# A change to a kernel

A Trainium2 kernel in Tile for eight cores. Each change is traced through the code before it is run; then its result is given, and at the end why.

## The reference

~~~python
import math
import jax, jax.numpy as jnp
from jax import lax
import numpy as np
D_MODEL = 1024
BATCH = 1
SEQ = 2048
DEPTH = 1
MIX_WIDTH = D_MODEL
CONV_WIDTH = MIX_WIDTH // 2
SSM_WIDTH = MIX_WIDTH - CONV_WIDTH
CONV_KERNEL = 31
SSM_GROUP = 16
SSM_GROUPS = SSM_WIDTH // SSM_GROUP
SSM_STATE = 64
IN_COLS = 2 * CONV_WIDTH + SSM_WIDTH
FFN_HIDDEN = ((8 * D_MODEL + 3 * 256 - 1) // (3 * 256)) * 256
DT_MIN = 1e-3
DT_MAX = 1e-1
NORM_EPS = 1e-6
kernel_name = "hybrid_conformer_s5_parallel_encoder"
def rms_norm(x, g):
    xf = x.astype(jnp.float32)
    y = xf * lax.rsqrt(jnp.mean(xf * xf, axis=-1, keepdims=True) + NORM_EPS)
    return (y * g.astype(jnp.float32)).astype(x.dtype)
def layer_norm(x, g, b):
    xf = x.astype(jnp.float32)
    mu = jnp.mean(xf, axis=-1, keepdims=True)
    var = jnp.mean(jnp.square(xf - mu), axis=-1, keepdims=True)
    y = (xf - mu) * lax.rsqrt(var + NORM_EPS)
    return (y * g.astype(jnp.float32) + b.astype(jnp.float32)).astype(x.dtype)
def depthwise_conv(h, w, b):
    c = h.shape[-1]
    y = lax.conv_general_dilated(
        h, w[:, None, :].astype(h.dtype), window_strides=(1,),
        padding=[(CONV_KERNEL // 2, CONV_KERNEL // 2)],
        dimension_numbers=("NWC", "WIO", "NWC"), feature_group_count=c)
    return y + b.astype(h.dtype)
def _linear_combine(e1, e2):
    a1, b1 = e1
    a2, b2 = e2
    return a2 * a1, a2 * b1 + b2
def s5_direction(u_c, a_re, a_im, log_dt, b_re, b_im, c_re, c_im, reverse):
    f32 = jnp.float32
    lam = lax.complex(a_re.astype(f32), a_im.astype(f32))
    dt = jnp.exp(log_dt.astype(f32))[:, None]
    a_bar = jnp.exp(lam * dt)
    b_bar = ((a_bar - 1.0) / lam)[:, :, None] * lax.complex(b_re.astype(f32), b_im.astype(f32))
    bu = jnp.einsum("blgh,gph->blgp", u_c, b_bar)
    a_seq = jnp.broadcast_to(a_bar, (1, u_c.shape[1]) + a_bar.shape)
    _, states = lax.associative_scan(_linear_combine, (a_seq, bu), reverse=reverse, axis=1)
    c_mat = lax.complex(c_re.astype(f32), c_im.astype(f32))
    return jnp.real(jnp.einsum("blgp,ghp->blgh", states, c_mat))
def s5_mixer(u, a_re, a_im, log_dt, b_re, b_im, c_re, c_im, d_skip, glu_w, glu_b):
    bsz, length, _ = u.shape
    uf = u.astype(jnp.float32).reshape(bsz, length, SSM_GROUPS, SSM_GROUP)
    u_c = uf.astype(jnp.complex64)
    y_fwd = s5_direction(u_c, a_re[0], a_im[0], log_dt[0], b_re[0], b_im[0], c_re[0], c_im[0], False)
    y_bwd = s5_direction(u_c, a_re[1], a_im[1], log_dt[1], b_re[1], b_im[1], c_re[1], c_im[1], True)
    y = (y_fwd + y_bwd).reshape(bsz, length, SSM_WIDTH) + d_skip.astype(jnp.float32) * uf.reshape(bsz, length, SSM_WIDTH)
    z = jax.nn.gelu(y)
    z = z * jax.nn.sigmoid(z @ glu_w.astype(jnp.float32) + glu_b.astype(jnp.float32))
    return z.astype(u.dtype)
def setup_float32(seed: int = 0) -> dict:
    key = jax.random.key(0)
    ks = jax.random.split(key, 24)
    f32 = jnp.float32
    L2 = (DEPTH, 2)
    def nrm(k, shape, scale):
        return jax.random.normal(k, shape, f32) * scale
    def gain(k, shape):
        return 1.0 + 0.05 * jax.random.normal(k, shape, f32)
    n_idx = jnp.arange(SSM_STATE, dtype=f32)
    a_im_base = jnp.broadcast_to(math.pi * n_idx, L2 + (SSM_GROUPS, SSM_STATE))
    return {
        "x": jax.random.normal(ks[0], (BATCH, SEQ, D_MODEL), f32),
        "mix_norm_pre": gain(ks[1], (DEPTH, D_MODEL)),
        "mix_norm_post": gain(ks[2], (DEPTH, D_MODEL)),
        "w_in": nrm(ks[3], (DEPTH, D_MODEL, IN_COLS), D_MODEL ** -0.5),
        "conv_dw_w": nrm(ks[4], (DEPTH, CONV_KERNEL, CONV_WIDTH), CONV_KERNEL ** -0.5),
        "conv_dw_b": nrm(ks[5], (DEPTH, CONV_WIDTH), 0.02),
        "conv_ln_g": gain(ks[6], (DEPTH, CONV_WIDTH)),
        "conv_ln_b": nrm(ks[7], (DEPTH, CONV_WIDTH), 0.02),
        "ssm_a_re": -0.5 + 0.01 * jax.random.normal(ks[8], L2 + (SSM_GROUPS, SSM_STATE), f32),
        "ssm_a_im": a_im_base + 0.01 * jax.random.normal(ks[9], L2 + (SSM_GROUPS, SSM_STATE), f32),
        "ssm_log_dt": jax.random.uniform(ks[10], L2 + (SSM_GROUPS,), f32, math.log(DT_MIN), math.log(DT_MAX)),
        "ssm_b_re": nrm(ks[11], L2 + (SSM_GROUPS, SSM_STATE, SSM_GROUP), (2 * SSM_GROUP) ** -0.5),
        "ssm_b_im": nrm(ks[12], L2 + (SSM_GROUPS, SSM_STATE, SSM_GROUP), (2 * SSM_GROUP) ** -0.5),
        "ssm_c_re": nrm(ks[13], L2 + (SSM_GROUPS, SSM_GROUP, SSM_STATE), (2 * SSM_STATE) ** -0.5),
        "ssm_c_im": nrm(ks[14], L2 + (SSM_GROUPS, SSM_GROUP, SSM_STATE), (2 * SSM_STATE) ** -0.5),
        "ssm_d": nrm(ks[15], (DEPTH, SSM_WIDTH), 1.0),
        "ssm_glu_w": nrm(ks[16], (DEPTH, SSM_WIDTH, SSM_WIDTH), SSM_WIDTH ** -0.5),
        "ssm_glu_b": nrm(ks[17], (DEPTH, SSM_WIDTH), 0.02),
        "w_out": nrm(ks[18], (DEPTH, MIX_WIDTH, D_MODEL), MIX_WIDTH ** -0.5),
        "ffn_norm_pre": gain(ks[19], (DEPTH, D_MODEL)),
        "ffn_norm_post": gain(ks[20], (DEPTH, D_MODEL)),
        "ffn_w_gate": nrm(ks[21], (DEPTH, D_MODEL, FFN_HIDDEN), D_MODEL ** -0.5),
        "ffn_w_up": nrm(ks[22], (DEPTH, D_MODEL, FFN_HIDDEN), D_MODEL ** -0.5),
        "ffn_w_down": nrm(ks[23], (DEPTH, FFN_HIDDEN, D_MODEL), FFN_HIDDEN ** -0.5),
    }
def reference_float32(x, mix_norm_pre, mix_norm_post, w_in, conv_dw_w, conv_dw_b, conv_ln_g, conv_ln_b,
              ssm_a_re, ssm_a_im, ssm_log_dt, ssm_b_re, ssm_b_im, ssm_c_re, ssm_c_im, ssm_d,
              ssm_glu_w, ssm_glu_b, w_out, ffn_norm_pre, ffn_norm_post, ffn_w_gate, ffn_w_up,
              ffn_w_down):
    for layer in range(DEPTH):
        h = rms_norm(x, mix_norm_pre[layer])
        proj = h @ w_in[layer]
        conv_val = proj[..., :CONV_WIDTH]
        conv_gate = proj[..., CONV_WIDTH:2 * CONV_WIDTH]
        u = proj[..., 2 * CONV_WIDTH:]
        c = conv_val * jax.nn.sigmoid(conv_gate)
        c = depthwise_conv(c, conv_dw_w[layer], conv_dw_b[layer])
        c = jax.nn.silu(layer_norm(c, conv_ln_g[layer], conv_ln_b[layer]))
        s = s5_mixer(u, ssm_a_re[layer], ssm_a_im[layer], ssm_log_dt[layer], ssm_b_re[layer],
                     ssm_b_im[layer], ssm_c_re[layer], ssm_c_im[layer], ssm_d[layer],
                     ssm_glu_w[layer], ssm_glu_b[layer])
        mixed = jnp.concatenate([c, s.astype(c.dtype)], axis=-1) @ w_out[layer]
        x = x + rms_norm(mixed, mix_norm_post[layer])
        h = rms_norm(x, ffn_norm_pre[layer])
        f = (jax.nn.silu(h @ ffn_w_gate[layer]) * (h @ ffn_w_up[layer])) @ ffn_w_down[layer]
        x = x + rms_norm(f, ffn_norm_post[layer])
    return x
_drawn_inputs = setup_float32
def setup_float32(seed=0):
    import zlib
    import numpy as np
    out = dict(_drawn_inputs(seed))
    spreads = {}
    factors = {'conv_ln_b': 4.017,
     'ssm_a_re': 200.0,
     'ssm_glu_b': 8.0,
     'ssm_a_im': 34.608,
     'ssm_log_dt': 37.296,
     'ssm_b_re': 48.248,
     'ssm_b_im': 48.28,
     'ssm_c_re': 47.488,
     'ssm_c_im': 48.432}
    for name, (base, spread) in spreads.items():
        noise = np.random.default_rng([zlib.crc32(name.encode()), seed]).standard_normal(out[name].shape)
        drawn = base * np.exp(spread * noise) if base else spread * noise
        out[name] = __import__('jax').numpy.asarray(drawn.astype(out[name].dtype))
    for name, factor in factors.items():
        out[name] = (out[name] * factor).astype(out[name].dtype)
    return out
def setup_inputs():
    return {k: jnp.asarray(v).astype(jnp.bfloat16) for k, v in setup_float32(0).items()}
def reference(**inputs):
    out = reference_float32(**{k: v.astype(jnp.float32) for k, v in inputs.items()})
    return jax.tree.map(lambda v: v.astype(jnp.bfloat16), out)
~~~

## The kernel

This version passes the check below. Parts that the changes do not touch are left out, as marked.

~~~python
import contextlib
import numpy as np
import ml_dtypes
import concourse.bass as bass
import concourse.tile as tile
from concourse import mybir
from concourse.libnrt import PhysicalAddress, get_dma_mask_from_physical, logical_to_physical_core_id
F32 = mybir.dt.float32
BF16 = mybir.dt.bfloat16
ALU = mybir.AluOpType
ACTF = mybir.ActivationFunctionType
NB = 2
T = 8 * NB
NC = 2048 // T
NK = T + 1 + NC
EPS = 1e-6
TWO_PI = 2.0 * np.pi
SIN_SCALE = 6.283185
MAGIC = 1.5 * 2.0 ** 23
def input_shard_spec():
    s8 = ("core_a", "core_b", "hbm")
    return {
        "conv_dw_w": (None, None, s8),
        "conv_dw_b": (None, s8),
    }
def kernel(tc, ins, outs):
    nc = tc.nc
    out = outs[0]
    PE, DVE, ACT, POOL = nc.tensor, nc.vector, nc.scalar, nc.gpsimd
    groups = [list(range(8))]
    ident_np = np.eye(128, dtype=np.float32)
    mask16_np = np.zeros((128, 16), np.float32)
    mask16_np[np.arange(128), np.arange(128) % 16] = 1.0
    shift_np = np.zeros((128, 352), np.float32)
    shift_np[np.arange(128), np.arange(128) + 112] = 1.0
    kk_np = np.tile(np.concatenate([np.arange(T + 1), T * np.arange(NC)]).astype(np.float32)[None], (128, 1))
    consts_np = np.concatenate([ident_np, mask16_np, shift_np, kk_np], axis=1).astype(ml_dtypes.bfloat16)
    NCON = consts_np.shape[1]
    consts_d = nc.inline_tensor(consts_np, name="consts_d")
    sync_dep = mybir.DependencyInfo(mybir.DependencyClass.Sync, mybir.DependencyReason.SCHED_ONLY)
    def after(load, inst):
        tc.add_manual_dep(load.ins, inst.ins.name, sync_dep, reason="keeps the DMA engines free for a send")
    with tc.sbuf_pool(name="sb", bufs=1) as sb, \
# ... lines 44 to 47 left out
        ea = early_stack.enter_context(tc.sbuf_pool(name="ea", bufs=1))
        def bank(dt=F32, cols=512):
            return psp.tile([128, cols], dt, name="ps", tag="ps")
        def slow(eng, out_, in_):
            return eng.dma_start(out=out_, in_=in_, allow_slow_non_contiguous=True)
        def chan_vec(name, n, behind=None):
            t_ = sb.tile([128, n], BF16, name="v_" + name)
            ld = slow(nc.sync, t_[:], ins[name][0].rearrange("(k p) -> p k", p=128))
            if behind is not None:
                after(ld, behind)
            return t_
        def chan_load(name, pat, behind):
            t_ = sb.tile([128, 4], BF16, name="v_" + name)
            after(slow(nc.sync, t_[:], ins[name][0].rearrange(pat, c=4)), behind)
            return t_
        QO, QN = 16, 56
        T0 = ea.tile([16, QN + 8, 4], BF16, name="T0")
        POOL.memset(T0[:], 0.0)
        pid = nc.sync.partition_id()
        mine = bass.ds(pid, 1)
        pid_g = POOL.partition_id()
        mine_g = bass.ds(pid_g, 1)
        consts = sb.tile([128, NCON], BF16, name="consts")
        nc.scalar.dma_start(out=consts[:], in_=consts_d[:])
        ident = consts[:, 0:128]
        mask16 = consts[:, 128:144]
        shift = consts[:, 144:496]
        kk = consts[:, 496:496 + NK]
        slow(nc.scalar, T0[:, QO:QO + 31, :], ins["conv_dw_w"][0].rearrange("k (h c) -> h k c", c=4))
        ACT.preload_act_table_set("exp_and_others")
        X = sb.tile([128, 2, 1024], BF16, name="X")
        xv = ins["x"][0].rearrange("(t n r) d -> r n t d", t=2, n=128, r=8)
        for t in range(2):
            nc.sync.dma_start(out=X[:, t, :], in_=xv[mine, :, t, :].rearrange("o n d -> (o n) d"))
        winv = ins["w_in"][0].rearrange("(k p) c -> p k c", p=128)
        win = {}
        def win_load(sec):
            win[sec] = ea.tile([128, 8, 512], BF16, name=f"win{sec}")
            for h in range(2 if sec else 1):
                ks = slice(4 * h, 4 * h + 4) if sec else slice(0, 8)
                nc.sync.dma_start(out=win[sec][:, ks], in_=winv[:, ks, sec:sec + 512])
        win_u = [ea.tile([128, 4, 512], BF16, name=f"win_u{i}") for i in range(2)]
        def win_u_load(i):
            nc.sync.dma_start(out=win_u[i][:], in_=winv[:, 4 * i:4 * i + 4, 1024:1536])
        a_raw = sb.tile([128, 2, 4], BF16, name="a_raw")
        ldt = sb.tile([128, 4], BF16, name="ldt")
        Bt = ea.tile([128, 2, 4, 16], BF16, name="Bt")
        Crow = ea.tile([128, 2, 64], BF16, name="Crow")
# ... lines 96 to 106 left out
        half_pi = sb.tile([128, 1], F32, name="half_pi")
        POOL.memset(half_pi[:], float(np.pi / 2))
        mhalf = sb.tile([128, 2], F32, name="mhalf")
        POOL.memset(mhalf[:], -0.5)
        ones = sb.tile([128, 128], BF16, name="ones")
# ... lines 112 to 121 left out
        dc0 = sb.tile([16, 4], BF16, name="dc0")
        slow(nc.sync, dc0[:], dv[mine].rearrange("o h c -> (o h) c"))
        win_load(0)
        junk = sb.tile([128, 1024], BF16, name="junk")
        def rstd_of(ss, parts, eps, name):
            r = wk.tile([128, 1], F32, name="rs_" + name)
            m = wk.tile([128, 1], F32, name="rm_" + name)
            if parts == 2:
                DVE.scalar_tensor_tensor(out=m[:], in0=ss[:, 0:1], scalar=eps, in1=ss[:, 1:2],
                                         op0=ALU.add, op1=ALU.add)
            else:
                DVE.tensor_scalar(out=m[:], in0=ss[:, 0:1], scalar1=eps, scalar2=None, op0=ALU.add)
            POOL.tensor_tensor(out=r[:], in0=m[:], in1=mhalf[:, 0:1], op=ALU.pow)
            return r
        def square_sum(src, ss, i, j=0):
            ACT.activation(out=junk[:, j:j + src.shape[-1]], in_=src, func=ACTF.Square, scale=1.0 / 32,
                           accum_out=ss[:, i:i + 1])
        def diagonal(r):
            d = wk.tile([128, 128], BF16, name="dgx")
            DVE.tensor_scalar(out=d[:], in0=ident, scalar1=r[:, 0:1], scalar2=None, op0=ALU.mult)
            return d
        def transposed(xs, d):
            pt = (bank(), bank())
            for k in range(8):
                PE.matmul(pt[k // 4][:, k % 4 * 128:(k % 4 + 1) * 128], lhsT=xs[:, k * 128:(k + 1) * 128], rhs=d[:],
                          start=True, stop=True)
            return pt
        def evacuate_v(pt, dst, t, g):
            DVE.tensor_tensor(out=dst[:, 0:4, t * 128:(t + 1) * 128],
                              in0=pt[0][:, 0:512].rearrange("p (k n) -> p k n", k=4),
                              in1=g[:, 0:4].unsqueeze(2).to_broadcast([128, 4, 128]), op=ALU.mult)
        def evacuate_a(pt, dst, t, gf):
            for k in range(4, 8):
                ACT.activation(out=dst[:, k, t * 128:(t + 1) * 128], in_=pt[1][:, (k - 4) * 128:(k - 3) * 128],
                               func=ACTF.Copy, scale=gf[:, k:k + 1])
        def evacuate(pt, dst, t, g, gf):
            evacuate_v(pt, dst, t, g)
            evacuate_a(pt, dst, t, gf)
        def warm(n):
            wb = bank()
            for _ in range(n):
                PE.matmul(wb[:], lhsT=ident, rhs=consts[:, 0:512], start=True, stop=True)
        tqp = bank()
        for s in range(8):
            PE.matmul(tqp[:, 0:4 * QN], lhsT=shift[0:16, 112 - 16 * s:240 - 16 * s], rhs=T0[:, s:s + QN, :].rearrange("p q c -> p (q c)"),
                      start=(s == 0), stop=(s == 7))
        Tq = ea.tile([128, QN, 4], BF16, name="Tq")
        gpre_f = sb.tile([128, 8], F32, name="gpre_f")
        hT = ea.tile([128, 8, 256], BF16, name="hT")
        sqs = [sb.tile([128, 2], F32, name=f"sqx{t}") for t in range(2)]
        npar = [0]
        def par(n=4, nm=None):
            npar[0] += 1
            return sb.tile([128, n], F32, name=nm or f"par{npar[0]}")
        def tt(o, a, b, op, eng=DVE):
            eng.tensor_tensor(out=o, in0=a, in1=b, op=op)
        def ts(o, a, s1, s2, o0, o1=None, eng=DVE):
            if o1 is None:
                eng.tensor_scalar(out=o, in0=a, scalar1=s1, scalar2=None, op0=o0)
            else:
                eng.tensor_scalar(out=o, in0=a, scalar1=s1, scalar2=s2, op0=o0, op1=o1)
        are, aim = a_raw[:, 0, :], a_raw[:, 1, :]
        xr, th, trn, rnd, fr, afr, sh, ch, lm, tmp, den = (par() for _ in range(11))
        mag = ea.tile([128, 4, T + 1], F32, name="mag")
        ang = ea.tile([128, 4, NK], F32, name="ang")
        angr = ea.tile([128, 4, NK], F32, name="angr")
        absa = ea.tile([128, 4, NK], F32, name="absa")
        Sn = ea.tile([128, 4, T + 1], F32, name="Sn")
        Cs = ea.tile([128, 4, T + 1], F32, name="Cs")
        Cb = ea.tile([128, 4, NC], BF16, name="Cb")
        S2 = ea.tile([128, 4, 2, NC], BF16, name="S2")
# ... lines 193 to 196 left out
        dt_ = sb.tile([128, 4], F32, name="dt_")
        rst = []
        junk_v = sb.tile([128, 512], BF16, name="junk_v")
        dgs, pts = [], []
        for t in range(2):
# ... lines 202 to 204 left out
            rst.append(rstd_of(sqs[t], 2, EPS, "n"))
        ACT.activation(out=dt_[:], in_=ldt[:], func=ACTF.Exp)
        ACT.copy(out=Tq[:].rearrange("p q c -> p (q c)"), in_=tqp[:, 0:4 * QN])
        warm(3)
# ... lines 209 to 211 left out
        tt(mag[:], kb(0, T + 1), pb(xr, T + 1), ALU.mult)
        ACT.activation(out=th[:], in_=xr[:], func=ACTF.Tanh, scale=0.5)
        ACT.activation(out=mag[:], in_=mag[:], func=ACTF.Exp)
        ACT.preload_act_table_set("silu_and_others")
# ... lines 216 to 233 left out
        uT = ea.tile([128, 4, 256], BF16, name="uT")
        cT = ea.tile([128, 4, 256], BF16, name="cT")
        U = ea.tile([128, 4, 256], BF16, name="U")
        Cc = ea.tile([128, 4, 256], BF16, name="Cc")
        ZS = ea.tile([128, 4, 256], BF16, name="ZS")
        CS = ea.tile([128, 4, 256], BF16, name="CS")
        Zr = ea.tile([128, 4, 256], BF16, name="Zr")
        Cr = ea.tile([128, 4, 256], BF16, name="Cr")
        A2A = "R (S h) c n -> S (R h) c n"
        def win_cols(k, sec, ct):
            if sec == 1024:
                return win_u[k // 4][:, k % 4, ct * 128:(ct + 1) * 128]
            return win[sec][:, k, :].rearrange("p (q c) -> p c q", c=4)[:, ct]
        with tc.collective(replica_groups=groups, shared_outs=[U[:], Cc[:], Zr[:], Cr[:]], sems=4) as cc:
            s_u, s_c, s_z, s_k = cc.sems
            def exchange(dst, src, sem):
                inc = cc.remote_dma_broadcast_einops(dst[:], src[:], remote_sem=sem, rearrange=A2A, sizes={"h": 16})
                cc.wait_inc(sem, inc, acquire=[dst[:]])
                return cc.last_trigger
            XS = ea.tile([128, 4, 2, NC + 2], BF16, name="XS")
            POOL.memset(XS[:, :, :, 0:1], 0.0)
            POOL.memset(XS[:, :, :, NC + 1:NC + 2], 0.0)
            CM = ea.tile([128, 4, 5, 8, 16], BF16, name="CM")
            def conv_matrix(ct):
                w_ = Tq[:, QO - 8:QO + 32, ct].rearrange("p (d t) -> p d t", t=8)[:, :, ::-1]
                POOL.tensor_tensor(out=CM[:, ct], in0=w_.unsqueeze(3).to_broadcast([128, 5, 8, 16]),
                                   in1=mask16.unsqueeze(1).unsqueeze(1).to_broadcast([128, 5, 8, 16]), op=ALU.mult)
            tt(ang[:, :, K2], kb(T + 1, NK), pb(fr, NC), ALU.mult, POOL)
            ts(angr[:, :, K2], ang[:, :, K2], MAGIC, -MAGIC, ALU.add, ALU.add, POOL)
            ACT.activation(out=sh[:], in_=fr[:], func=ACTF.Sin, scale=SIN_SCALE / 2)
            ACT.activation(out=ch[:], in_=afr[:], func=ACTF.Sin, scale=-SIN_SCALE / 2, bias=half_pi[:])
            evacuate_a(pts[0], hT, 0, gpre_f)
            ACT.activation(out=Sn[:], in_=ang[:, :, K1], func=ACTF.Sin, scale=SIN_SCALE)
            ACT.activation(out=Cs[:], in_=absa[:, :, K1], func=ACTF.Sin, scale=-SIN_SCALE, bias=half_pi[:])
            evacuate_a(pts[1], hT, 1, gpre_f)
            Pr = ea.tile([128, 4, T + 1], F32, name="Pr")
            Pi = ea.tile([128, 4, T + 1], F32, name="Pi")
            E1, q1, q2, w1, w2 = par(), par(), par(), par(8), par(8)
            cq2 = sb.tile([128, 2, 4], F32, name="cq2")
# ... lines 273 to 292 left out
            PrE = ea.tile([128, 4, T + 1, 16], BF16, name="PrE")
            PiE = ea.tile([128, 4, T + 1, 16], BF16, name="PiE")
            bq = ea.tile([128, 4, 2, 2, 16], BF16, name="bq")
            bt = [ea.tile([128, 2, 4, 16], F32, name=f"bt{i}") for i in range(2)]
# ... lines 297 to 301 left out
            DVE.scalar_tensor_tensor(out=bq[:, :, 1, 0], in0=bt[1][:, 0], scalar=-1.0, in1=bt[1][:, 1], op0=ALU.mult, op1=ALU.subtract)
            def spread(d, P_, E_, copy):
                copy(out=E_[:, 2 * d:2 * d + 2], in_=P_[:, 2 * d:2 * d + 2].unsqueeze(3).to_broadcast([128, 2, T + 1, 16]))
            S5 = [128, 2, 2, T, 16]
            def product(o_, d, x, E_, q, w_, sel, eng=DVE):
                tt(o_[:, x], E_[:, 2 * d + x, sel].unsqueeze(1).to_broadcast([128, 2, T, 16]),
                   q[:, 2 * d + x, w_].unsqueeze(2).to_broadcast([128, 2, T, 16]), ALU.mult, eng)
# ... lines 309 to 312 left out
            tB1 = ea.tile(S5, BF16, name="tB1")
            product(tB1, 1, 0, PiE, bq, 1, slice(0, T), POOL)
            up_ = [bank() for _ in range(4)]
            def u_part(ct, ks, ts_=slice(0, 256)):
                for k in ks:
                    PE.matmul(up_[ct][:, ts_], lhsT=win_cols(k, 1024, ct), rhs=hT[:, k, ts_],
                              start=(k == 0 and ts_.start == 0), stop=(k == 7), skip_group_check=True)
# ... lines 320 to 330 left out
            gluw = ea.tile([128, 4, 512], BF16, name="gluw")
            wout = ea.tile([128, 8, 1024], BF16, name="wout")
            gpost = sb.tile([128, 1024], BF16, name="gpost")
            ld = nc.sync.dma_start(out=gluw[:], in_=ins["ssm_glu_w"][0].rearrange("(c q) j -> q c j", c=4))
            after(ld, t_u)
            ld = nc.sync.dma_start(out=wout[:, 0:4, :], in_=ins["w_out"][0, 0:512].rearrange("(q c) j -> q c j", c=4))
            after(ld, t_u)
            gf_pre = chan_vec("ffn_norm_pre", 8, t_u)
            cln_g, cln_b = chan_load("conv_ln_g", "(q c) -> q c", t_u), chan_load("conv_ln_b", "(q c) -> q c", t_u)
            glu_b = chan_load("ssm_glu_b", "(c q) -> q c", t_u)
            cbias = sb.tile([128, 4], BF16, name="cbias")
            after(slow(nc.sync, cbias[:],
                       ins["conv_dw_b"][0].rearrange("(h c) -> h c", c=4).unsqueeze(0).to_broadcast([8, 16, 4])), t_u)
            ld = nc.sync.dma_start(out=wout[:, 4:8, :], in_=ins["w_out"][0, 512:1024].rearrange("(c q) j -> q c j", c=4))
            after(ld, t_u)
            wgv = ins["ffn_w_gate"][0].rearrange("(k p) c -> p k c", p=128)
            wuv = ins["ffn_w_up"][0].rearrange("(k p) c -> p k c", p=128)
            wdv = ins["ffn_w_down"][0].rearrange("(k p) c -> p k c", p=128)
            HC = (5, 5, 6, 6)
            wgc, wuc = [None] * 4, [None] * 4
            def ffn_tiles(i, pool):
                c0, c1 = sum(HC[:i]) * 128, sum(HC[:i + 1]) * 128
                wgc[i] = pool.tile([128, 8, c1 - c0], BF16, name=f"wg{i}", tag=f"wg{i}")
                wuc[i] = pool.tile([128, 8, c1 - c0], BF16, name=f"wu{i}", tag=f"wu{i}")
            def ffn_load(i, which, ks=slice(0, 8), behind=None):
                c0, c1 = sum(HC[:i]) * 128, sum(HC[:i + 1]) * 128
                w_, v_ = (wgc, wgv) if which == 0 else (wuc, wuv)
                ld = nc.sync.dma_start(out=w_[i][:, ks], in_=v_[:, ks, c0:c1])
                if behind is not None:
                    after(ld, behind)
            GT, OT = ([ea.tile([128, 2, 2, T, 16], BF16, name=f"{nm}{d}") for d in range(2)] for nm in ("GT", "OT"))
            def table(dst, d, q, sel, op, eng=DVE, tB=None):
                tA = wk.tile(S5, BF16, name="tA")
                made = tB is not None
                tB = tB if made else wk.tile(S5, BF16, name="tB")
                for x in range(2):
                    product(tA, d, x, PrE, q, 0, sel, eng)
                    if not made:
                        product(tB, d, x, PiE, q, 1, sel, eng)
                tt(dst[d][:], tA[:], tB[:], op, eng)
            rev = slice(T - 1, None, -1)
            rr = ea.tile([128, 2, 2, 2, NC], F32, name="rr")
            G = [ea.tile([128, 2, NB, 128], BF16, name=f"G{x}") for x in range(4)]
            def g_part(x):
                p = bank(BF16, 2 * NB * 128)
                for ri in range(2):
                    for i in range(NB):
                        o = (ri * NB + i) * 128
                        PE.transpose(p[:, o:o + 128], GT[x // 2][:, x % 2, ri, 8 * i:8 * i + 8, :].rearrange("p k h -> p (k h)"), ident)
                ACT.copy(out=G[x][:].rearrange("p a b c -> p (a b c)"), in_=p[:])
            table(GT, 0, bq, rev, ALU.add)
            ACT.activation(out=S2[:, :, 0, :], in_=ang[:, :, K2], func=ACTF.Sin, scale=SIN_SCALE)
            table(GT, 1, bq, slice(0, T), ALU.add, tB=tB1)
            gp = [bank() for _ in range(4)]
            def gate(ct, j, sec, ks=range(8)):
                for k in ks:
                    PE.matmul(gp[ct][:, j * 256:(j + 1) * 256], lhsT=win_cols(k, sec, ct), rhs=hT[:, k, :],
                              start=(k == 0), stop=(k == 7))
            tgs = [None] * 4
            def gate_tanh(ct):
                tg = ea.tile([128, 256], F32, name=f"tg{ct}")
                ACT.activation(out=tg[:], in_=gp[ct][:, 0:256], func=ACTF.Tanh, scale=0.5)
                tgs[ct] = tg
            gate(0, 0, 512, range(4))
# ... lines 395 to 404 left out
            cq = ea.tile([128, 4, 2, 2, 16], BF16, name="cq")
# ... lines 406 to 411 left out
            Dd = ea.tile([16, 4, 16], BF16, name="Dd")
# ... lines 413 to 422 left out
            for cp in range(2):
                POOL.tensor_copy(out=rr[:, cp].rearrange("p d r m -> p d (r m)"),
                                 in_=mag[:, cp::2, T:T + 1].to_broadcast([128, 2, 2 * NC]))
            POOL.memset(rr[:, :, :, :, 0:1], 0.0)
            table(OT, 1, cq, slice(T, 0, -1), ALU.subtract, POOL)
            for ct in range(4):
                conv_matrix(ct)
            Uv = U[:].rearrange("p c (m i) -> p c i m", i=NB)
            Vs = ea.tile([128, 2, 2, 2, NC], BF16, name="Vs")
# ... lines 432 to 446 left out
            Vm = ea.tile([128, 2, 2, 2, NC], BF16, name="Vm")
            Vt = ea.tile([128, 2, 2, 2, NC], BF16, name="Vt")
            zz = ea.tile([128, 2, 2, 2, NC], BF16, name="zz")
# ... lines 450 to 453 left out
            def demodulate(cp):
                tt(Vm[:, cp], Vs[:, cp], coef[cp][0], ALU.mult)
                tt(Vt[:, cp], Vs[:, cp, :, ::-1, :], coef[cp][1], ALU.mult)
                tt(Vm[:, cp], Vm[:, cp], Vt[:, cp], ALU.add)
            def scan(cp):
                DVE.tensor_tensor_scan(out=fl(zz[:, cp]), data0=fl(rr[:, cp]), data1=fl(Vm[:, cp]), initial=0.0,
                                       op0=ALU.mult, op1=ALU.add)
            def modulate(cp):
                tt(Vm[:, cp], zz[:, cp], coef[cp][0], ALU.mult)
                tt(Vt[:, cp], zz[:, cp, :, ::-1, :], coef[cp][1], ALU.mult)
                tt(XS[:, cp, :, 1:NC + 1], Vm[:, cp, 0], Vt[:, cp, 0], ALU.subtract)
                tt(XS[:, 2 + cp, :, NC:0:-1], Vm[:, cp, 1], Vt[:, cp, 1], ALU.subtract)
            lngf = sb.tile([128, 2, 4], F32, name="lngf")
            POOL.tensor_copy(out=lngf[:, 0], in_=cln_g[:])
            POOL.tensor_copy(out=lngf[:, 1], in_=cln_b[:])
            gbh = sb.tile([128, 4], F32, name="gbh")
            ts(gbh[:], glu_b[:], 0.5, None, ALU.mult, eng=POOL)
            gfpre_f = sb.tile([128, 8], F32, name="gfpre_f")
            POOL.tensor_copy(out=gfpre_f[:], in_=gf_pre[:])
            def value(ct):
                gate(ct, 1, 0)
            def gated(ct):
                DVE.scalar_tensor_tensor(out=cT[:, ct, :], in0=tgs[ct][:], scalar=1.0, in1=gp[ct][:, 256:512],
                                         op0=ALU.add, op1=ALU.mult)
# ... lines 478 to 507 left out
            KL = ea.tile([128, 2, 64], BF16, name="KL")
# ... lines 509 to 523 left out
            M = ea.tile([128, 4, 2 * NB - 1, 128], BF16, name="M")
# ... lines 525 to 539 left out
            t_c = exchange(Cc, cT, s_c)
# ... lines 541 to 552 left out
            for cp in range(2):
# ... lines 554 to 564 left out
                for c2 in range(2):
                    ct = 2 * cp + c2
                    ACT.activation(out=ZS[:, ct, :], in_=yp[ct][:, 0:256], func=ACTF.Gelu_apprx_tanh)
            t_z = exchange(Zr, ZS, s_z)
            for ct in range(4):
                p = bank()
                for n_, di in enumerate((2, 0, 1, 3, 4)):
                    d = di - 2
                    lo, hi = max(0, -d), 256 - max(0, d)
                    PE.matmul(p[:, lo:hi], lhsT=CM[:, ct, di].rearrange("p t h -> p (t h)"),
                              rhs=Cc[:, ct, lo + d:hi + d], start=(n_ == 0), stop=(n_ == 4))
                ACT.activation(out=CS[:, ct, :], in_=p[:, 0:256], func=ACTF.Identity, scale=0.5, bias=cbias[:, ct:ct + 1])
            t_k = exchange(Cr, CS, s_k)
            ffn_load(0, 0, behind=t_k)
            ld = nc.sync.dma_start(out=gpost[:], in_=ins["mix_norm_post"][0:1, :].to_broadcast([128, 1024]))
            after(ld, t_k)
            ffn_load(0, 1, slice(4, 8), t_k)
            ffn_load(0, 1, slice(0, 4), t_k)
            gfpp = {}
            for n in (64, 32):
                q = 128 // n
                gfpp[n] = sb.tile([128, 1024 // q], BF16, name=f"gfpp{n}")
# ... lines 587 to 592 left out
            xc = ea.tile([128, 4, 256], BF16, name="xc", tag="uT")
            sq = ea.tile([128, 4, 256], BF16, name="sq", tag="cT")
            Zh = ea.tile([128, 4, 256], BF16, name="Zh", tag="Vt")
            ts(Zh[:], Zr[:], 0.5, None, ALU.mult)
            mixs = ea.tile([128, 4, 256], BF16, name="mixs", tag="Cc")
            mixc = ea.tile([128, 4, 256], BF16, name="mixc", tag="U")
            def glu(jt):
                p = bank()
                for ct in range(4):
                    PE.matmul(p[:, 0:256], lhsT=gluw[:, ct, jt * 128:(jt + 1) * 128],
                              rhs=Zr[:, ct, :], start=(ct == 0), stop=(ct == 3))
                gth = ea.tile([128, 256], BF16, name=f"gth{jt}", tag=f"tg{jt}")
                ACT.activation(out=gth[:], in_=p[:, 0:256], func=ACTF.Tanh, scale=0.5, bias=gbh[:, jt:jt + 1])
                return gth
            def glu_mul(jt, gth):
                DVE.scalar_tensor_tensor(out=mixs[:, jt, :], in0=gth[:], scalar=1.0, in1=Zh[:, jt, :],
                                         op0=ALU.add, op1=ALU.mult)
            mo = [[bank() for _ in range(2)] for _ in range(2)]
            def wout_part(t, k0, k1, hfs=range(2)):
                for hf, k in [(hf, k) for hf in hfs for k in range(k0, k1)]:
                    mx = mixs if k < 4 else mixc
                    PE.matmul(mo[t][hf][:], lhsT=mx[:, k % 4, t * 128:(t + 1) * 128],
                              rhs=wout[:, (k + 4) % 8, hf * 512:(hf + 1) * 512], start=(k == 0), stop=(k == 7))
            mups, vaps, lrps, vrs = ([None] * 2 for _ in range(4))
            tok = [slice(0, 128), slice(128, 256)]
            def mean(t):
                mups[t] = bank()
                for ct in range(4):
                    PE.matmul(mups[t][:, 0:128], lhsT=ones[:], rhs=Cr[:, ct, tok[t]], start=(ct == 0), stop=(ct == 3))
            def centre(t):
                mu = wk.tile([128, 128], BF16, name="mu")
                DVE.tensor_copy(out=mu[:], in_=mups[t][:, 0:128])
                tt(xc[:, :, tok[t]], Cr[:, :, tok[t]], mu[:].unsqueeze(1).to_broadcast([128, 4, 128]), ALU.subtract)
            def squares(t):
                tt(sq[:, :, tok[t]], xc[:, :, tok[t]], xc[:, :, tok[t]], ALU.mult)
            def variance(t):
                vaps[t] = bank()
                for ct in range(4):
                    PE.matmul(vaps[t][:, 0:1], lhsT=sq[:, ct, tok[t]], rhs=ones[:, 0:1], start=(ct == 0), stop=(ct == 3))
                va = wk.tile([128, 1], F32, name="va")
                vrs[t] = wk.tile([128, 1], BF16, name="vr")
                ts(va[:], vaps[t][:, 0:1], EPS, None, ALU.add)
                POOL.tensor_tensor(out=vrs[t][:], in0=va[:], in1=mhalf[:, 0:1], op=ALU.pow)
# ... lines 636 to 649 left out
            def columns_x():
                pt = bank()
                for k in range(4, 8):
                    PE.matmul(pt[:, (k - 4) * 128:(k - 3) * 128], lhsT=X[:, 0, k * 128:(k + 1) * 128],
                              rhs=ident, start=(k == 4), stop=False, skip_group_check=True)
                return pt
            def columns_m(pt):
                d = diagonal(r1[0])
                for k in range(4, 8):
                    PE.matmul(pt[:, (k - 4) * 128:(k - 3) * 128], lhsT=gpb[0][:, k * 128:(k + 1) * 128],
                              rhs=d[:], start=False, stop=(k == 7), skip_group_check=True)
            def half_residual(t, hf):
                DVE.scalar_tensor_tensor(out=X1[:, t, HS[hf]], in0=gpb[t][:, HS[hf]], scalar=r1[t][:, 0:1],
                                         in1=X[:, t, HS[hf]], op0=ALU.mult, op1=ALU.add)
            def columns(t, ks):
                pt = bank(BF16, 1024)
                for k in ks:
                    PE.transpose(pt[:, k % 4 * 128:(k % 4 + 1) * 128], X1[:, t, k * 128:(k + 1) * 128], ident)
                return pt
            def gained(t):
                for hf in range(2):
                    square_sum(mo[t][hf][:], sums[t][0], hf, hf * 512)
                DVE.tensor_tensor(out=gpb[t][:, HS[0]], in0=mo[t][0][:], in1=gpost[:, HS[0]], op=ALU.mult)
                r1[t] = rstd_of(sums[t][0], 2, EPS, "p")
                DVE.tensor_tensor(out=gpb[t][:, HS[1]], in0=mo[t][1][:], in1=gpost[:, HS[1]], op=ALU.mult)
# ... lines 675 to 699 left out
            HS = [slice(0, 512), slice(512, 1024)]
            sums = [[wk.tile([128, 2], F32, name=nm) for nm in ("pss", "ssn")] for t in range(2)]
            X1 = sb.tile([128, 2, 1024], BF16, name="X1")
            gpb = [sb.tile([128, 1024], BF16, name=f"gpb{t}") for t in range(2)]
# ... lines 704 to 715 left out
        wd = la.tile([128, 22, 1024], BF16, name="wd")
        for i in range(2):
            nc.sync.dma_start(out=wd[:, i * 11:(i + 1) * 11, :], in_=wdv[:, i * 11:(i + 1) * 11, :])
        NS = 5
        hid = la.tile([128, 22, 256], BF16, name="hid")
        hps = {}
        def up_gate(ht, ns):
            p = hps.setdefault(ht, None) or bank()
            hps[ht] = p
            ci = next(i for i in range(4) if ht < sum(HC[:i + 1]))
            ho = ht - sum(HC[:ci])
            for j, w_ in enumerate((wgc[ci], wuc[ci])):
                for k in range(8):
                    PE.matmul(p[:, j * 256 + ns.start:j * 256 + ns.stop], lhsT=w_[:, k, ho * 128:(ho + 1) * 128],
                              rhs=h2T[:, k, ns], start=(k == 0), stop=(k == 7))
        def hidden(ht):
            p = hps[ht]
            sg = wk.tile([128, 256], F32, name="sg")
            DVE.tensor_tensor(out=sg[:], in0=p[:, 0:256], in1=R2[:], op=ALU.mult)
            ACT.activation(out=sg[:], in_=sg[:], func=ACTF.Silu)
            DVE.tensor_tensor(out=hid[:, ht, :], in0=sg[:], in1=p[:, 256:512], op=ALU.mult)
        h2T = la.tile([128, 8, 256], BF16, name="h2T")
        def residual_squares(t):
            for hf in range(2):
                square_sum(X1[:, t, HS[hf]], sums[t][1], hf, hf * 512)
# ... lines 741 to 747 left out
        def up_gate_k(ht, k):
            for jj, w_ in enumerate((wgc[0], wuc[0])):
                PE.matmul(hps[ht][:, jj * 256:jj * 256 + 128], lhsT=w_[:, k, ht * 128:(ht + 1) * 128],
                          rhs=h2T[:, k, 0:128], start=(k == 4 and jj == 0), stop=(k == 3), skip_group_check=True)
# ... lines 752 to 764 left out
        ones_1 = la.tile([128, 128], BF16, name="ones_1")
        POOL.memset(ones_1[:], 1.0)
        R2 = la.tile([128, 256], F32, name="R2")
        dg = [[la.tile([128, 128], BF16, name=f"dg{t}{i}") for i in range(2)] for t in range(2)]
        r2c = la.tile([128, 2], F32, name="r2c")
# ... lines 770 to 775 left out
        def row_scales():
            rb = bank()
            for t in range(2):
                for i in range(2):
                    PE.matmul(rb[:, t * 128:(t + 1) * 128], lhsT=ones_1[:], rhs=dg[t][i][:], start=(i == 0), stop=(i == 1))
            ACT.copy(out=R2[:], in_=rb[:, 0:256])
# ... lines 782 to 790 left out
        eps_t = sb.tile([128, 1], F32, name="eps_t")
        POOL.memset(eps_t[:], EPS)
        pairs = {}
        for n in (64, 32):
            q = 128 // n
            pairs[n] = sb.tile([128, 128], BF16, name=f"pairs{n}")
# ... lines 797 to 801 left out
        pairs_f = sb.tile([128, 128], F32, name="pairs_f")
        POOL.tensor_copy(out=pairs_f[:], in_=pairs[32][:])
        pieces = [(0, 64), (64, 64), (128, 64), (192, 32), (224, 32)]
        NP = len(pieces)
        X1p = [la.tile([128, 8 * n], BF16, name=f"X1p{b}") for b, (_, n) in enumerate(pieces)]
        r2p = la.tile([128, NP], F32, name="r2p")
# ... lines 808 to 813 left out
        r2q = la.tile([128, NP], F32, name="r2q")
        POOL.tensor_tensor(out=r2q[:], in0=r2p[:], in1=r2p[:], op=ALU.mult)
        finp = [la.tile([128, 8 * n], BF16, name=f"finp{b}") for b, (_, n) in enumerate(pieces)]
        everyp = [sb.tile([128, 8, 8 * n] if b + 1 < NP else [128, 2, 1024], BF16, name=f"everyp{b}", tag=("wg0", "wu0", "wg1", "wu1", "everyp4")[b])
                  for b, (_, n) in enumerate(pieces)]
        with tc.collective(replica_groups=groups, shared_outs=[e_[:] for e_ in everyp], sems=2 * NP) as cc:
            def to_root(dst, src, sems, rows=None):
                for arm in tc.SwitchCoreId([mybir.EngineType.Pool], n=128):
                    rank = arm.logical % 8
# ... lines 823 to 834 left out
                    if rank == 0:
                        for i in range(2):
                            cc.wait_inc(sems[i], len(moves) * sum(m_.bit_count() for m_ in masks[4 * i:4 * i + 4]),
                                        acquire=[dst[:, 4 * i:4 * i + 4, :] if rows is None else dst[:, i, :]])
            def down(b, ks):
                t0, n = pieces[b]
                for k in ks:
                    for c in range(128 // n):
                        PE.matmul(fps[b][c * n:(c + 1) * n, 0:8 * n], lhsT=hid[:, k, t0:t0 + n],
                                  rhs=wd[:, k, c * 8 * n:(c + 1) * 8 * n], start=(k == 0), stop=(k == 21),
                                  tile_position=(0, c * n))
# ... lines 846 to 864 left out
            for b, (t0, n) in enumerate(pieces):
                fp = fps[b][:, 0:8 * n]
                ssp = wk.tile([128, 1], F32, name="ssp")
                square_sum(fp, ssp, 0)
                halves = [ssp]
                if b + 1 < NP:
                    halves = [wk.tile([128, 1], BF16, name=f"half{i}") for i in range(2)]
# ... lines 872 to 879 left out
                rmp = wk.tile([128, 1], F32, name="rmp")
                rp = wk.tile([128, 1], F32, name="rp")
                ACT.activation(out=rmp[:], in_=sp_[:, 0:1], func=ACTF.Sqrt, scale=r2q[:, b:b + 1], bias=eps_t[:])
                tpp = la.tile([128, 512], F32, name="tpp", bufs=2)
# ... lines 884 to 896 left out
~~~

## The check

Each version is built for the chip and then run in the instruction-level simulator with its race detector on. The run must end, and the outputs must be finite and agree with the reference within bounds. A version can fail by a data race, a semaphore race, a deadlock, NaN or inf, wrong values, a read of memory that it has not written, or a refusal by the build. The simulator fills memory that was never written with NaN and refuses most reads of bytes that still belong to an earlier tile. Tile gives a tile its slot at its first write; tiles of one tag take their slots in the order in which the code first writes them, while other ready work may be reordered; a deadlock over slots is found when the kernel is built.

## Change 1, to the kernel above

~~~diff
--- before.py
+++ after.py
@@ -29,12 +29,12 @@
     PE, DVE, ACT, POOL = nc.tensor, nc.vector, nc.scalar, nc.gpsimd
     groups = [list(range(8))]
     ident_np = np.eye(128, dtype=np.float32)
-    mask16_np = np.zeros((128, 16), np.float32)
-    mask16_np[np.arange(128), np.arange(128) % 16] = 1.0
+    mask8_np = np.zeros((128, 8), np.float32)
+    mask8_np[np.arange(128), np.arange(128) % 8] = 1.0
     shift_np = np.zeros((128, 352), np.float32)
     shift_np[np.arange(128), np.arange(128) + 112] = 1.0
     kk_np = np.tile(np.concatenate([np.arange(T + 1), T * np.arange(NC)]).astype(np.float32)[None], (128, 1))
-    consts_np = np.concatenate([ident_np, mask16_np, shift_np, kk_np], axis=1).astype(ml_dtypes.bfloat16)
+    consts_np = np.concatenate([ident_np, mask8_np, shift_np, kk_np], axis=1).astype(ml_dtypes.bfloat16)
     NCON = consts_np.shape[1]
     consts_d = nc.inline_tensor(consts_np, name="consts_d")
     sync_dep = mybir.DependencyInfo(mybir.DependencyClass.Sync, mybir.DependencyReason.SCHED_ONLY)
@@ -60,8 +60,8 @@
             t_ = sb.tile([128, 4], BF16, name="v_" + name)
             after(slow(nc.sync, t_[:], ins[name][0].rearrange(pat, c=4)), behind)
             return t_
-        QO, QN = 16, 56
-        T0 = ea.tile([16, QN + 8, 4], BF16, name="T0")
+        QO, QN = 16, 48
+        T0 = ea.tile([16, QN + 15, 8], BF16, name="T0")
         POOL.memset(T0[:], 0.0)
         pid = nc.sync.partition_id()
         mine = bass.ds(pid, 1)
@@ -70,10 +70,11 @@
         consts = sb.tile([128, NCON], BF16, name="consts")
         nc.scalar.dma_start(out=consts[:], in_=consts_d[:])
         ident = consts[:, 0:128]
-        mask16 = consts[:, 128:144]
-        shift = consts[:, 144:496]
-        kk = consts[:, 496:496 + NK]
-        slow(nc.scalar, T0[:, QO:QO + 31, :], ins["conv_dw_w"][0].rearrange("k (h c) -> h k c", c=4))
+        mask8 = consts[:, 128:136]
+        shift = consts[:, 136:488]
+        kk = consts[:, 488:488 + NK]
+        for j in range(2):
+            slow(nc.scalar, T0[8 * j:8 * j + 8, QO - j:QO - j + 31, :], ins["conv_dw_w"][0].rearrange("k (h e) -> h k e", e=8))
         ACT.preload_act_table_set("exp_and_others")
         X = sb.tile([128, 2, 1024], BF16, name="X")
         xv = ins["x"][0].rearrange("(t n r) d -> r n t d", t=2, n=128, r=8)
@@ -163,9 +164,10 @@
                 PE.matmul(wb[:], lhsT=ident, rhs=consts[:, 0:512], start=True, stop=True)
         tqp = bank()
         for s in range(8):
-            PE.matmul(tqp[:, 0:4 * QN], lhsT=shift[0:16, 112 - 16 * s:240 - 16 * s], rhs=T0[:, s:s + QN, :].rearrange("p q c -> p (q c)"),
+            PE.matmul(tqp[:, 0:8 * QN], lhsT=shift[0:16, 112 - 16 * s:240 - 16 * s],
+                      rhs=T0[:, 2 * s:2 * s + QN, :].rearrange("p q e -> p (q e)"),
                       start=(s == 0), stop=(s == 7))
-        Tq = ea.tile([128, QN, 4], BF16, name="Tq")
+        Tq = ea.tile([128, QN, 8], BF16, name="Tq")
         gpre_f = sb.tile([128, 8], F32, name="gpre_f")
         hT = ea.tile([128, 8, 256], BF16, name="hT")
         sqs = [sb.tile([128, 2], F32, name=f"sqx{t}") for t in range(2)]
@@ -204,8 +206,8 @@
                                      op0=ALU.mult, op1=ALU.mult, accum_out=sqs[t][:, 1:2])
             rst.append(rstd_of(sqs[t], 2, EPS, "n"))
         ACT.activation(out=dt_[:], in_=ldt[:], func=ACTF.Exp)
-        ACT.copy(out=Tq[:].rearrange("p q c -> p (q c)"), in_=tqp[:, 0:4 * QN])
-        warm(3)
+        ACT.copy(out=Tq[:].rearrange("p q e -> p (q e)"), in_=tqp[:, 0:8 * QN])
+        warm(1)
         dgs.append(diagonal(rst[0]))
         tt(xr[:], are, dt_[:], ALU.mult)
         tt(trn[:], aim, dt_[:], ALU.mult)
@@ -243,9 +245,16 @@
         def win_cols(k, sec, ct):
             if sec == 1024:
                 return win_u[k // 4][:, k % 4, ct * 128:(ct + 1) * 128]
-            return win[sec][:, k, :].rearrange("p (q c) -> p c q", c=4)[:, ct]
+            return win[sec][:, k, :].rearrange("p (q e) -> p e q", e=8)[:, ct]
         with tc.collective(replica_groups=groups, shared_outs=[U[:], Cc[:], Zr[:], Cr[:]], sems=4) as cc:
             s_u, s_c, s_z, s_k = cc.sems
+            def exchange_halves(dst, src, sem):
+                inc = 0
+                for b in range(2):
+                    r_ = slice(b * 64, b * 64 + 64)
+                    inc += cc.remote_dma_broadcast_einops(dst[r_], src[r_], remote_sem=sem, rearrange=A2A, sizes={"h": 8})
+                cc.wait_inc(sem, inc, acquire=[dst[:]])
+                return cc.last_trigger
             def exchange(dst, src, sem):
                 inc = cc.remote_dma_broadcast_einops(dst[:], src[:], remote_sem=sem, rearrange=A2A, sizes={"h": 16})
                 cc.wait_inc(sem, inc, acquire=[dst[:]])
@@ -253,11 +262,11 @@
             XS = ea.tile([128, 4, 2, NC + 2], BF16, name="XS")
             POOL.memset(XS[:, :, :, 0:1], 0.0)
             POOL.memset(XS[:, :, :, NC + 1:NC + 2], 0.0)
-            CM = ea.tile([128, 4, 5, 8, 16], BF16, name="CM")
-            def conv_matrix(ct):
-                w_ = Tq[:, QO - 8:QO + 32, ct].rearrange("p (d t) -> p d t", t=8)[:, :, ::-1]
-                POOL.tensor_tensor(out=CM[:, ct], in0=w_.unsqueeze(3).to_broadcast([128, 5, 8, 16]),
-                                   in1=mask16.unsqueeze(1).unsqueeze(1).to_broadcast([128, 5, 8, 16]), op=ALU.mult)
+            CM = ea.tile([128, 8, 3, 16, 8], BF16, name="CM")
+            def conv_matrix(e):
+                w_ = Tq[:, :, e].rearrange("p (d t) -> p d t", t=16)[:, :, ::-1]
+                POOL.tensor_tensor(out=CM[:, e], in0=w_.unsqueeze(3).to_broadcast([128, 3, 16, 8]),
+                                   in1=mask8.unsqueeze(1).unsqueeze(1).to_broadcast([128, 3, 16, 8]), op=ALU.mult)
             tt(ang[:, :, K2], kb(T + 1, NK), pb(fr, NC), ALU.mult, POOL)
             ts(angr[:, :, K2], ang[:, :, K2], MAGIC, -MAGIC, ALU.add, ALU.add, POOL)
             ACT.activation(out=sh[:], in_=fr[:], func=ACTF.Sin, scale=SIN_SCALE / 2)
@@ -333,14 +342,22 @@
             gpost = sb.tile([128, 1024], BF16, name="gpost")
             ld = nc.sync.dma_start(out=gluw[:], in_=ins["ssm_glu_w"][0].rearrange("(c q) j -> q c j", c=4))
             after(ld, t_u)
-            ld = nc.sync.dma_start(out=wout[:, 0:4, :], in_=ins["w_out"][0, 0:512].rearrange("(q c) j -> q c j", c=4))
-            after(ld, t_u)
+            for a in range(2):
+                ld = nc.sync.dma_start(out=wout[a * 64:a * 64 + 64, 0:4, :],
+                                       in_=ins["w_out"][0, 0:512].rearrange("(q a c) j -> a q c j", a=2, c=4)[a])
+                after(ld, t_u)
             gf_pre = chan_vec("ffn_norm_pre", 8, t_u)
-            cln_g, cln_b = chan_load("conv_ln_g", "(q c) -> q c", t_u), chan_load("conv_ln_b", "(q c) -> q c", t_u)
+            def conv_vec(name):
+                t_ = sb.tile([128, 4], BF16, name="v_" + name)
+                for a in range(2):
+                    after(slow(nc.sync, t_[a * 64:a * 64 + 64], ins[name][0].rearrange("(q a c) -> a q c", a=2, c=4)[a]), t_u)
+                return t_
+            cln_g, cln_b = conv_vec("conv_ln_g"), conv_vec("conv_ln_b")
             glu_b = chan_load("ssm_glu_b", "(c q) -> q c", t_u)
             cbias = sb.tile([128, 4], BF16, name="cbias")
-            after(slow(nc.sync, cbias[:],
-                       ins["conv_dw_b"][0].rearrange("(h c) -> h c", c=4).unsqueeze(0).to_broadcast([8, 16, 4])), t_u)
+            for a in range(2):
+                after(slow(nc.sync, cbias[a * 64:a * 64 + 64], ins["conv_dw_b"][0].rearrange("(h a c) -> a h c", a=2, c=4)[a]
+                           .unsqueeze(0).to_broadcast([8, 8, 4])), t_u)
             ld = nc.sync.dma_start(out=wout[:, 4:8, :], in_=ins["w_out"][0, 512:1024].rearrange("(c q) j -> q c j", c=4))
             after(ld, t_u)
             wgv = ins["ffn_w_gate"][0].rearrange("(k p) c -> p k c", p=128)
@@ -384,8 +401,12 @@
             gp = [bank() for _ in range(4)]
             def gate(ct, j, sec, ks=range(8)):
                 for k in ks:
-                    PE.matmul(gp[ct][:, j * 256:(j + 1) * 256], lhsT=win_cols(k, sec, ct), rhs=hT[:, k, :],
-                              start=(k == 0), stop=(k == 7))
+                    for a in range(2):
+                        o = j * 256 + a * 128
+                        for b in range(2):
+                            PE.matmul(gp[ct][b * 64:b * 64 + 64, o:o + 128], lhsT=win_cols(k, sec, 4 * a + ct),
+                                      rhs=hT[:, k, b::2], start=(k == 0 and a == 0), stop=(k == 7), tile_position=(0, b * 64),
+                                      skip_group_check=True)
             tgs = [None] * 4
             def gate_tanh(ct):
                 tg = ea.tile([128, 256], F32, name=f"tg{ct}")
@@ -426,7 +447,8 @@
             POOL.memset(rr[:, :, :, :, 0:1], 0.0)
             table(OT, 1, cq, slice(T, 0, -1), ALU.subtract, POOL)
             for ct in range(4):
-                conv_matrix(ct)
+                for a in range(2):
+                    conv_matrix(4 * a + ct)
             Uv = U[:].rearrange("p c (m i) -> p c i m", i=NB)
             Vs = ea.tile([128, 2, 2, 2, NC], BF16, name="Vs")
             for cp in range(2):
@@ -537,7 +559,7 @@
             gate(3, 1, 0, range(4, 8))
             modulate(0)
             gated(3)
-            t_c = exchange(Cc, cT, s_c)
+            t_c = exchange_halves(Cc, cT, s_c)
             ffn_tiles(0, sb)
             ffn_tiles(1, sb)
             modulate(1)
@@ -568,13 +590,17 @@
             t_z = exchange(Zr, ZS, s_z)
             for ct in range(4):
                 p = bank()
-                for n_, di in enumerate((2, 0, 1, 3, 4)):
-                    d = di - 2
-                    lo, hi = max(0, -d), 256 - max(0, d)
-                    PE.matmul(p[:, lo:hi], lhsT=CM[:, ct, di].rearrange("p t h -> p (t h)"),
-                              rhs=Cc[:, ct, lo + d:hi + d], start=(n_ == 0), stop=(n_ == 4))
-                ACT.activation(out=CS[:, ct, :], in_=p[:, 0:256], func=ACTF.Identity, scale=0.5, bias=cbias[:, ct:ct + 1])
-            t_k = exchange(Cr, CS, s_k)
+                for b in range(2):
+                    for n_, d in enumerate((0, -1, 1)):
+                        lo, hi = max(0, -d), 128 - max(0, d)
+                        for a in range(2):
+                            PE.matmul(p[a * 64:a * 64 + 64, b * 128 + lo:b * 128 + hi],
+                                      lhsT=CM[:, 4 * a + ct, d + 1, 8 * b:8 * b + 8, :].rearrange("p t h -> p (t h)"),
+                                      rhs=Cc[:, ct, a * 128 + lo + d:a * 128 + hi + d], start=(n_ == 0), stop=(n_ == 2),
+                                      tile_position=(0, a * 64), skip_group_check=True)
+                ACT.activation(out=CS[:, ct, :].rearrange("p (m b) -> p b m", b=2),
+                               in_=p[:, 0:256].rearrange("p (b m) -> p b m", b=2), func=ACTF.Identity, scale=0.5, bias=cbias[:, ct:ct + 1])
+            t_k = exchange_halves(Cr, CS, s_k)
             ffn_load(0, 0, behind=t_k)
             ld = nc.sync.dma_start(out=gpost[:], in_=ins["mix_norm_post"][0:1, :].to_broadcast([128, 1024]))
             after(ld, t_k)
~~~

### Trace

1. Hunks in order.
- `mask16_np` becomes `mask8_np`, 8 columns wide. `shift` moves to columns 136:488 and `kk` to 488 onward.
- `T0` becomes [16, 63, 8] with `QN = 48`, and two loads fill it on partitions 0:8 and 8:16.
- `tqp` takes 384 columns, `Tq` is [128, 48, 8], and `warm(3)` becomes `warm(1)`.
- `win_cols` splits a section by e=8. `exchange_halves` is added. `CM` becomes [128, 8, 3, 16, 8].
- `wout[:, 0:4]`, `cln_g`, `cln_b` and `cbias` are loaded in partition halves.
- `gate` issues four 64-column matmuls per k, and `conv_matrix` runs eight times.
- `t_c` and `t_k` come from `exchange_halves`. The conv loop runs over b, d, a, and its ACT write is interleaved.

2. Constants. With T=16 and NC=128, NK=145 and NCON=128+8+352+145=633. The slices 0:128, 128:136, 136:488 and 488:633 meet exactly, and `warm` reading 0:512 stays inside. Does anything still say `mask16`? The printed user, `conv_matrix`, is changed. Left-out lines may contain others, and the verdict does not rest on them.

3. `T0`. The local weight has 64 columns, so `"k (h e) -> h k e"` with e=8 gives [8, 31, 8]. That fits `T0[8*j:8*j+8, 16-j:47-j, :]`. Row 8j+h at position q therefore holds w[q-16+j], and `POOL.memset(T0[:], 0.0)` supplies zero elsewhere. The loads follow the memset through overlapping bytes and do not overlap each other. These are DMAs, so a start at partition 8 meets no engine-lane rule.

4. `tqp`. `shift[p, p+112]=1`, so the slice starting at 112-16s sends row p to output partition 16s+p.
- For s=0 the rhs covers q 0..47; for s=3, 6..53; for s=7, 14..61. All are below 63.
- Partition 16s+8j+h at q gets w[q+2s+j-16]. With tau=2s+j, `Tq[8*tau+h, q, e] = w[q+tau-16]`.
- 384 fp32 columns fit one bank. `start=(s==0)` writes all 128 partitions, with zeros where nothing is routed, and the later trips add.

5. `CM`. The reversed view reads q=16d'+15-t, giving w[16(d'-1)+tau-t+15]. The reference needs k = input - output + 15. With input 16(M+d)+tau and output 16M+t, that is k=16d+tau-t+15, so d'=d+1, as `CM[:, 4*a+ct, d+1, ...]` indexes. Indices outside 0..30 hit zeros. The mask on p%8 matches h in partition 8*tau+h. Each operand is [128,3,16,8] in SBUF, legal on POOL.

6. `gate` indices. `"(t n r) d -> r n t d"` puts token 8m+R at column m=t*128+n of core R. With m=2M+b the token is 16M+8b+R, so `hT[:, k, b::2]` yields M=0..127. `win_cols(k, sec, 4*a+ct)` is [128, 64], channel 8q+4a+ct. The output is partition 64b+q, column j*256+a*128+M. `gate_tanh` reads 0:256 and `gated` pairs it with 256:512 in the same layout.

7. Are the `gate` accumulation bits right? At k=0 the order is (a0,b0) start, (a0,b1) start, (a1,b0), (a1,b1).
- By the Trainium skill's PSUM page, a starting matmul clears the whole bank only over the 32-partition quadrants it writes. b=0 clears partitions 0..63, b=1 clears 64..127.
- The a=1 writes then find clear bits in their own columns and overwrite.
- Trip k=1, or k=4 in a second call, adds everywhere; k=7 is the last.
- Starting j=1 clears the bits of j=0, but not its data. The old code also cleared the bank there, but the closing reason is that a finished group needs no further bits. Some calls are left out, so the completion of j=0 before j=1 is only partly visible.
- Both b tiles have row position 0 and differ in column. The tiling warning concerns row tiles. The start partition of the output equals `b*64`, as required.

8. First exchange. For a 64-partition slice and h=8, S is 8. Sender R's row 64b+8S+h goes to core S, row 64b+8R+h, which is 8(8b+R)+h. Since the token phase is 8b+R, this is tau, the layout `CM` expects. Channel 64S+8h+e agrees with the shard of `conv_dw_w`.

9. Can its wait pass early? Two sends increment `sem`, and `inc +=` accumulates both returned counts before one `cc.wait_inc(sem, inc, acquire=[dst[:]])`. Early completions of the second send cannot reach the total without those of the first. The single acquire covers both halves. `last_trigger` names only the second send, but it merely delays loads through `after`; data safety does not rest on it.

10. Conv matmuls. For b=0, d=0, both a tiles start and write columns 0..127. d=-1 uses output 1:128 from `Cc` at a*128+0..126; d=1 uses output 0:127 from a*128+1..127. Neither crosses the a boundary. Then b=1, d=0 clears the bits of the whole bank for its quadrants. Does that lose b=0? Its three d passes precede it, matmuls complete in program order, and data is not cleared. All 256 columns on 128 partitions are written before ACT reads. Both b passes read the same `CM[:, e]` and `Cc`, so readiness gives no reason to issue b=1 first.

11. Output order. lhsT columns `8*b:8*b+8` produce partition 64a+8R+h and token 16M+8b+R. ACT writes CS column 2M+b through `"p (m b) -> p b m"`, restoring m. `cbias` broadcasts over R and selects `"(h a c) -> a h c"[a]`, [8,8,4] into 64 rows, in the same order. ACT reads fp32 PSUM and writes bf16 SBUF.

12. Second exchange. Core R receives row 64a+8S+h from S, so row 64a+q holds channel 8q+4a+ct. `"(q a c) j -> a q c j"` and `conv_vec` use exactly that. The means sum over partitions and ct, so they are unaffected by the permutation.

13. Other. Growth is 1024 B (`CM`), 320 B (`Tq`) and 496 B (`T0`), less 16 B of consts; the total cannot be formed. The fewer `warm` matmuls write a bank that no printed line reads. No pool tag or slot order changes.

14. Weighing. No printed line yields a fault. The riskiest new access is the half-partition broadcast sharing one semaphore, closed by the summed `inc`. Next is the starting b=1 matmul in a live bank, closed by b=0 finishing first. What remains open is the builder's handling of 64-row broadcasts and the unseen space total. The forecast is that the version passes.

Verdict before the run: it passes the check (chance of passing: 79 in 100).

### Result

The version passed the check.

## Why change 1 passed

A near version gave wrong values:

~~~text
AssertionError: relative error 1.933812e-01 > 2e-2
assert 0.19338121007990736 < 0.02
~~~

From that version to this one:

~~~diff
--- before.py
+++ after.py
@@ -406,5 +406,5 @@
                         for b in range(2):
                             PE.matmul(gp[ct][b * 64:b * 64 + 64, o:o + 128], lhsT=win_cols(k, sec, 4 * a + ct),
-                                      rhs=hT[:, k, b::2], start=(k == 0), stop=(k == 7), tile_position=(0, b * 64),
+                                      rhs=hT[:, k, b::2], start=(k == 0 and a == 0), stop=(k == 7), tile_position=(0, b * 64),
                                       skip_group_check=True)
             tgs = [None] * 4
~~~

The easiest place to break was the accumulation in `gate`. Halves `a=0` and `a=1` are two open groups in one PSUM bank, on the same partitions: `gp[ct][b * 64:b * 64 + 64, o:o + 128]`, with `o` differing by 128 columns. The k loop is outside the a loop, so the groups interleave.

The deciding rule is in the Trainium skill's PSUM page: a matmul that starts a group clears the written-bits of the whole bank on each 32-partition quadrant it writes, and leaves the data.

The near version had `start=(k == 0)`. There the `a=1` start at k=0 clears the bits that `a=0` has just set. At k=1 the `a=0` matmul finds clear bits and overwrites. Those columns lose the k=0 product, 128 of 1024 input rows, and keep k=1 to 7. The `a=1` columns stay whole. The message names no line, but `start=` is the one line that differs, and a finite relative error of 0.193 against 2e-2 fits a lost term.

`start=(k == 0 and a == 0)` makes the `a=0` matmul the one start per column tile. The `a=1` matmul then meets clear bits in its own columns, overwrites at k=0 and adds from k=1. The two `b` tiles write different quadrants, so neither clears the other's bits.

The trace in hindsight. Step 7 decided the case: its order (a0,b0), (a0,b1), (a1,b0), (a1,b1) and its quadrant-wide clear fit both runs: the near failure needs the clear to reach the other half's columns, and the pass needs it to stay off the other `b` tile's quadrants. Step 14 nonetheless passed over `gate` and put the half-partition broadcast first, "the riskiest new access", with the conv start next; the near run shows that `gate` held the risk. The result settles, for the simulator, the open doubts over the 64-row broadcasts and the unseen space total. Step 7 left the completion of j=0 before j=1 to partly left-out lines, and step 2 did the same for other users of `mask16`; both are settled by the pass. Step 10 leaned on scheduling, "readiness gives no reason to issue b=1 first", and the right values show that no harmful interleaving occurred in this run. Nothing was run on a chip.

To carry over. When a change splits one accumulating matmul into column halves of the same PSUM bank and partitions with the k loop outermost, check that one matmul per quadrant carries the start flag and that it is issued before the other half's first write.
